# A change to a kernel

A Trainium2 kernel in raw Bass. Each change is traced through the code before it is run; then its result is given, and at the end why.

## The inputs

From the reference program:

~~~python
D_MODEL = 1024
BATCH = 1
SEQ = 1024
DEPTH = 2
DEC_BATCH = 8
DEC_SEQ = 4
PAST_LEN = 1024
PAGE_SIZE = 128
MIX_WIDTH = D_MODEL
M_HEADS = 4
M_DV = (MIX_WIDTH // 2) // M_HEADS
M_DK = M_DV // 2
M_WIDTH = M_HEADS * M_DV
M_CHUNK = 64
GATE_CAP = 15.0
A_HEADS = 4
A_NOPE = 128
A_ROPE = 64
A_DV = (MIX_WIDTH - M_WIDTH) // A_HEADS
A_WIDTH = A_HEADS * A_DV
Q_RANK = 384
KV_RANK = 256
LAT_DIM = KV_RANK + A_ROPE
ROPE_THETA = 10000.0
Q_BLOCK = 128
D_FF = 2816
CONV_W = 3
PLE_DIM = 256
EPS = 1e-6
IN_SIZES = (M_HEADS * M_DK, M_HEADS * M_DK, M_WIDTH, M_WIDTH, M_HEADS, M_HEADS, Q_RANK, KV_RANK, A_ROPE)
kernel_name = 'hymba_mlstm_mla_convffn_step'
~~~

The reference program's inputs, by name, type and shape:

~~~text
x_prompt: float32 [1, 1024, 1024]
x_sample: float32 [8, 4, 1024]
p_prompt: float32 [2, 1, 1024, 256]
p_sample: float32 [2, 8, 4, 256]
cache_mla: float32 [2, 80, 128, 320]
state_mlstm_C: float32 [2, 8, 4, 64, 128]
state_mlstm_n: float32 [2, 8, 4, 64]
state_mlstm_m: float32 [2, 8, 4]
state_ffn_conv: float32 [2, 8, 2, 5632]
page_table: int32 [8, 8]
norm_mix: float32 [2, 1024]
w_in: float32 [2, 1024, 2248]
m_gate_bias: float32 [2, 2, 4]
m_norm: float32 [2, 4, 128]
mla_q_norm: float32 [2, 384]
mla_w_uq: float32 [2, 384, 768]
mla_kv_norm: float32 [2, 256]
mla_w_uk: float32 [2, 256, 4, 128]
mla_w_uv: float32 [2, 256, 4, 128]
w_out: float32 [2, 1024, 1024]
norm_ffn: float32 [2, 1024]
ffn_w_up: float32 [2, 1024, 5632]
ffn_conv: float32 [2, 3, 5632]
ffn_conv_b: float32 [2, 5632]
ffn_w_down: float32 [2, 2816, 1024]
ple_norm: float32 [2, 1024]
ple_w_gate: float32 [2, 1024, 1024]
ple_w_proj: float32 [2, 256, 1024]
final_norm: float32 [1024]
~~~

## The kernel

This version passes the check below. Parts that the changes do not touch are left out, as marked.

~~~python
import contextlib
import math
from contextlib import ExitStack
import numpy as np
import concourse.bass as bass
from concourse import mybir
F32 = mybir.dt.float32
F32R = mybir.dt.float32r
I32 = mybir.dt.int32
ALU = mybir.AluOpType
ACT = mybir.ActivationFunctionType
AXX = mybir.AxisListType.X
P = 128
D_MODEL, SEQ, DEPTH = 1024, 1024, 2
DEC_BATCH, DEC_SEQ, PAGE, N_PAGES = 8, 4, 128, 8
M_HEADS, M_DK, M_DV = 4, 64, 128
A_HEADS, A_NOPE, A_ROPE, A_DV = 4, 128, 64, 128
Q_RANK, KV_RANK = 384, 256
# ... lines 19 to 21 left out
NS = DEC_BATCH * DEC_SEQ
NT = SEQ + NS
NC = 3
CH = NT // NC
TT = SEQ // P + 1
NTP = TT * P
JW = 2048
# ... lines 29 to 33 left out
KW, VW = KV_RANK + RW, KV_RANK
MW = KW + VW
PW = N_PAGES * MW
C_ID, C_PERM, C_ONE, C_ST, C_QK, C_SEL = 0, P, 2 * P, 3 * P, 4 * P, 5 * P
# ... lines 38 to 45 left out
V_CB = V_CW + 2 * FT * CONV_W
# ... lines 47 to 49 left out
M_KR = M_CKV + 2 * NT
M_CATM = M_KR + NT
M_CATA = M_CATM + 4 * NT
M_QR = M_CATA + 4 * NT
# ... lines 54 to 57 left out
M_V = M_CQ + 3 * NT
# ... lines 59 to 62 left out
M_CQH = M_SSQ + 4 * TT + 4
M_UQ = M_CQH + 3 * NT
M_CS = M_UQ + 2 * 768 + 4 * 768
M_SQ = M_CS + 2 * NT
M_KROT = M_SQ + 2304
# ... lines 68 to 74 left out
    def at(self, word, name, shape, dt=F32):
        assert word % 8 == 0 and word + math.prod(shape[1:]) <= SLAB, name
        return self.nc.alloc_sbuf_tensor_at(name, shape, dt, offset=self.base + 4 * word)
# ... lines 78 to 107 left out
    ph = Phase(nc, names)
# ... lines 109 to 111 left out
class Chain:
    def __init__(self, eng, sem, base=0):
        self.eng, self.sem, self.base, self.n = eng, sem, base, 0
    def __call__(self, instruction):
        self.n += 1
        instruction.then_inc(self.sem, 1)
        self.eng.wait_ge(self.sem, self.base + self.n)
RING = dict(stage_loaded=2, hi_made=1, lo_made=1)
class WeightRing:
    def __init__(self, take, ph, name, slots=2, stages=None, width=JW, take_parts=None):
        self.ph = ph
# ... lines 123 to 126 left out
    def load(self, sp, j, src, width, slot=None, half=None, free=None):
# ... lines 128 to 133 left out
    def hi(self, act, j, width, used=None, slot=None, half=None, dst=None):
        slot = j % 2 if slot is None else slot
        half = j // self.stages if half is None else half
        staged = slot % self.stages
        act.wait_ge(self.ph["stage_loaded"][staged], (half + 1) * 16)
        if used is not None:
            act.wait_ge(*used)
        dst = self.parts[:, slot] if dst is None else dst
        act.activation(dst[:, 0, 0:width], self.stage[:, staged, 0:width], ACT.Copy).then_inc(self.ph["hi_made"], 1)
    def lo(self, dve, j, width, slot=None, dst=None):
        slot = j % 2 if slot is None else slot
        dve.wait_ge(self.ph["hi_made"], j + 1)
        dst = self.parts[:, slot] if dst is None else dst
        dve.tensor_tensor(dst[:, 1, 0:width], self.stage[:, slot % self.stages, 0:width], dst[:, 0, 0:width].bitcast(F32),
                          ALU.subtract).then_inc(self.ph["lo_made"], 1)
# ... lines 149 to 155 left out
        self.cos_sin = op["cos_sin"]
# ... lines 157 to 176 left out
        self.lat_out = op["lat_out"]
# ... lines 178 to 181 left out
def ds1(i):
    return bass.ds(i, 1)
def chunk(c):
    return slice(c * CH, (c + 1) * CH)
NORM = dict(sum_made=1, rt_made=1, rb_made=1, spread_done=1, spread_made=1, hf_made=1, nhi_made=1, nlo_made=1)
def token_tile(c):
    at = c * P if c < TT - 1 else NT - P
    return slice(at, at + P)
class Norm:
    def __init__(self, take, ph, core, name, source, scaled_to, gain, out=None):
        self.ph, self.core, self.source, self.scaled_to = ph, core, source, scaled_to
        self.gain, self.out = gain, out
        self.columns = take(f"{name}_norm_columns", [P, 2, TT])
    def sums(self, pe):
        for c in range(TT):
            mm = pe.matmul(self.core.psum[:, 0, c:c + 1], self.core.norm[:, token_tile(c)],
                           self.core.ones[:, 0:1], start=(c == 0), stop=True, skip_group_check=True)
        mm.then_inc(self.ph["sum_made"], 1)
# ... lines 200 to 206 left out
    def spread(self, pe):
        pe.wait_ge(self.ph["rb_made"], 1)
        for c in range(TT):
            tr = pe.transpose(self.core.psum[:, 1 + c // 4, c % 4 * P:(c % 4 + 1) * P],
# ... lines 211 to 213 left out
    def keep(self, act):
        for i in range(3):
            act.wait_ge(self.ph["spread_done"], i + 1)
            src = self.core.psum[:, 1 + i, :] if i < 2 else self.core.psum[:, 3, P - NS:P]
            dst = self.core.norm[:, 512 * i:512 * (i + 1)] if i < 2 else self.core.norm[:, SEQ:NT]
            act.activation(dst, src, ACT.Copy).then_inc(self.ph["spread_made"], 1)
    def scale(self, dve, k):
        dve.scalar_tensor_tensor(self.scaled_to(k), self.source(k), self.gain[:, k:k + 1], self.core.norm[:],
                                 ALU.mult, ALU.mult).then_inc(self.ph["hf_made"], 1)
# ... lines 223 to 230 left out
class Squares:
    def __init__(self, take, ph, core, name):
        self.ph, self.core = ph, core
        self.sq = take(f"{name}_squares", [P, 2, CH])
    def square(self, act, X, g):
# ... lines 236 to 238 left out
        dst = self.core.norm[:, chunk(c)] if t == 0 else self.sq[:, g % 2, :]
        act.activation(dst, X[:, t, chunk(c)], ACT.Square).then_inc(self.ph["sq_made"], 1)
    def add(self, dve, g):
# ... lines 242 to 248 left out
def first_squares(nc, core):
    with ExitStack() as st:
        take = core.slab.bump(0)
        X = take("x_first", [P, KX, NT])
        ph, block = st.enter_context(phase(nc, **SQUARES, x_loaded=KX, x_stored=KX))
        squares = Squares(take, ph, core, "first")
# ... lines 255 to 277 left out
        ph, block = st.enter_context(phase(nc, **NORM, x_loaded=KX, y_stored=KX))
        norm = Norm(take, ph, core, "final_norm", lambda k: X[:, k, :], lambda k: X[:, k, :], gain)
# ... lines 280 to 303 left out
def first_job(pe, ph, ps, W, H, split, groups=2 * NC):
# ... lines 305 to 315 left out
MIX_TILES = [("last", 0), ("og", 0)], [("k", 0)], [("v", 0)], [("v", 1)], [("q", 0), ("q", 1)], \
# ... lines 317 to 326 left out
def mix_projection(nc, core, mem):
    l = core.l
    ckv, kr, cq, qT, kTM, vTM = mem.ckv, mem.kr, mem.cq, mem.qT, mem.kTM, mem.vTM
    rows, cwc, hS, ssq = mem.rows, mem.cwc, mem.hS, mem.ssq
# ... lines 331 to 334 left out
    JOBS = len(MIX_TILES)
    MIXED = START[5]
    B_D, B_A, B_S, B_KT, B_UPD, B_NUM = 3, 4, 5, 7, 7, 3
    with ExitStack() as st:
# ... lines 339 to 346 left out
        def view(at, n, pattern=None, rows_=P, **sizes):
# ... lines 348 to 353 left out
        kT = view(512, 512, "p (b h n) -> p b h n", b=2, h=2)
# ... lines 355 to 361 left out
        ig, lf, b_, m_ = (cq[0:4, i, :] if i < 3 else ckv[0:4, 0, :] for i in range(4))
        reset = ckv[0:4, 1, :]
        ph, block = st.enter_context(phase(
            nc, **RING, **NORM, mm_done=1, bank_free=1, og_stored=2, ones_made=1, x_loaded=XS,
# ... lines 366 to 372 stand in the diff
        ps = core.psum
        def bank(g):
            return g if g < 8 else (g - 8) % NB
# ... lines 376 to 378 left out
        def _(sp):
            def weights(j):
                ring.load(sp, j, core.w_in[ds1(l), j].rearrange("l p n -> (l p) n"), JW)
# ... lines 382 to 385 left out
            def out_gate(n):
                t, c = n // NC, n % NC
                g = next(g for g, (_, _, kind, tile, c_) in enumerate(GROUPS) if (kind, tile, c_) == ("og", t, c))
                sp.wait_ge(ph["bank_free"], g + 1)
                sp.dma_start(core.og_dram[:, t, chunk(c)], og[:, n % 2, :]).then_inc(ph["og_stored"][n % 2], 16)
# ... lines 391 to 395 left out
            sp.dma_start(m0[:], core.m_in[ds1(l)].rearrange("l h b -> (l h) b")).then_inc(ph["gates_loaded"], 16)
# ... lines 397 to 429 left out
        def _(dve):
# ... lines 431 to 502 left out
            def outputs(c):
# ... lines 504 to 513 left out
                for i in range(2):
                    dve.tensor_tensor(vTM[:, c, i::2, 0:M_DV], num[:, i, :, 0:M_DV],
                                      den[:, 1, i::2].unsqueeze(2).to_broadcast([P, 2, M_DV]),
                                      ALU.mult).then_inc(ph["h_made"], 1)
                dve.wait_ge(ph["qa_made"], 3 * (c + 1))
                for h in range(M_HEADS):
                    s = state[part(h), h // 2, :]
                    dve.scalar_tensor_tensor(s, s, last[part(h), c % 2, h:h + 1],
                                             ps[part(h), B_UPD, (h // 2) * DV1:(h // 2 + 1) * DV1],
                                             ALU.mult, ALU.add).then_inc(ph["state_made"], 1)
# ... lines 524 to 533 left out
            ring.lo(dve, 1, JW)
            gates_first()
            ring.lo(dve, 2, JW)
            gates_rest()
            core.gate_steps = gate_step.n
            ring.lo(dve, 3, JW)
            ring.lo(dve, 4, JW)
            gate_columns()
# ... lines 542 to 550 stand in the diff
        @block.scalar
        def _(act):
            n_og = 0
            def evacuate(g):
# ... lines 555 to 557 left out
                src = ps[:, bank(g), 0:CH]
                if kind == "last":
                    act.activation(gates[:, 0, chunk(c)], src[64:68], ACT.Copy)
                    act.activation(gates[:, 1, chunk(c)], src[96:100], ACT.Copy)
                    act.activation(kr[64:128, chunk(c)], src[0:64], ACT.Copy)
                    act.activation(kr[0:64, chunk(c)], src[0:64], ACT.Copy).then_inc(ph["bank_free"], 1)
                elif kind in TOKEN_MAJOR:
                    to, fro = (slice(0, P), slice(0, P)) if c < TT - 1 else (slice(0, NS), slice(P - NS, P))
                    src = ps[fro, bank(g), 0:256]
                    if kind == "k":
                        act.activation(kTM[to, c, :], src, ACT.Copy, scale=M_DK ** -0.5)\
                           .then_inc(ph["bank_free"], 1)
                    else:
                        act.activation(vTM[to, c, 2 * t:2 * t + 2, 0:M_DV],
                                       src.rearrange("p (h n) -> p h n", h=2), ACT.Copy)\
                           .then_inc(ph["bank_free"], 1)
                elif kind == "og":
                    if n_og >= 2:
                        act.wait_ge(ph["og_stored"][n_og % 2], 16 * (n_og // 2))
                    act.activation(og[:, n_og % 2, :], src, ACT.Copy).then_inc(ph["bank_free"], 1)
                    n_og += 1
                else:
                    dst = (qT if kind == "q" else cq if kind == "cq" else ckv)[:, t, chunk(c)]
                    act.activation(dst, src, ACT.Copy).then_inc(ph["bank_free"], 1)
# ... lines 582 to 585 left out
            def gate_logs():
# ... lines 587 to 589 left out
                act.activation(gates[:, 1, :], gates[:, 1, :], ACT.Exp, scale=-GATE_CAP).then_inc(ph["gate_act"], 1)
# ... lines 591 to 593 left out
            def gate_exps():
# ... lines 595 to 598 left out
                act.activation(cwr[64:68, 0:NT], m_, ACT.Exp, scale=-1.0).then_inc(ph["gate_act"], 1)
            def decays(c):
# ... lines 601 to 603 left out
                act.activation(kT[:, c % 2], ps[:, B_KT, 0:256].rearrange("p (h n) -> p h n", h=2),
                               ACT.Copy).then_inc(ph["kT_made"], 1)
                act.wait_ge(ph["dm_made"], c + 1)
                for h in range(M_HEADS):
                    ac = act.activation(dm[:, c % 2, h, :], dm[:, c % 2, h, :], ACT.Exp,
                                        bias=cwc[:, c, h:h + 1])
                ac.then_inc(ph["decay_made"], 1)
            def squares(c):
                act.wait_ge(ph["h_made"], 2 * (c + 1))
                for h in range(M_HEADS):
                    if c or h:
# ... lines 615 to 620 stand in the diff
            for k in range(KX):
                norm.high(act, k)
                if k == 4:
                    ring.hi(act, 1, JW)
# ... lines 625 to 629 left out
                    gate_exps()
            act.wait_ge(ph["state_zeroed"], 2)
            act.wait_ge(ph["cwc_made"], 2)
# ... lines 633 to 638 stand in the diff
        @block.tensor
        def _(pe):
            def dense(g):
                j, i, kind, t, c = GROUPS[g]
                if g in START:
                    pe.wait_ge(ph["lo_made"], j + 1)
                if g >= 8:
                    pe.wait_ge(ph["bank_free"], evacuated_before(g))
                W = ring.parts[:, j % 2]
# ... lines 648 to 658 left out
            def gate_columns():
                pe.wait_ge(ph["gate_act"], 6)
                pe.wait_ge(ph["bank_free"], 8)
                for c in range(TT):
                    tr = pe.transpose(ps[:, B_D + c // 5, (c % 5) * 96:(c % 5) * 96 + 96],
                                      cwr[:, c * P:(c + 1) * P], core.ident[0:96, 0:96])
                    if c in (4, 8):
                        tr.then_inc(ph["gate_tr"], 1)
            def spread(c):
# ... lines 668 to 678 left out
                for hp in range(2):
                    tr = pe.transpose(ps[:, B_KT, hp * P:(hp + 1) * P], kTM[:, c, hp * P:(hp + 1) * P],
# ... lines 681 to 712 left out
            pe.wait_ge(ph["lo_made"], 1)
# ... lines 714 to 728 left out
def mla_prepare(nc, core, mem):
    l = core.l
    at = core.slab.at
    C = SEQ // P
    ckv, kr, cq, qT, kTM, vTM = mem.ckv, mem.kr, mem.cq, mem.qT, mem.kTM, mem.vTM
    rows, cwc, hS, ssq = mem.rows, mem.cwc, mem.hS, mem.ssq
    catm, qn, qr, kn, vt = mem.cat, mem.qn, mem.qr, mem.kn, mem.vt
    latp = at(M_CATA, "lat_parts", [P, 2, 2, NT], F32R)
    cqh = at(M_CQH, "cq_high", [P, 3, NT], F32R)
    cql = at(M_CQ, "cq_low", [P, 3, NT], F32R)
    qrot = at(M_CQH, "q_rotated", [P, 2, NT])
    krot = at(M_KROT, "k_rotated", [P, NT])
# ... lines 741 to 749 stand in the diff
    kw = take("ks_weighted", [NS, 256])
    kT = take("ks_T", [P, 2, NS])
    dm = take("ds_in", [NS, 4, NS])
# ... lines 753 to 758 left out
    kwb = at(M_SQ, "ks_by_sequence", [NS, DEC_BATCH, 256])
    ukv = at(M_SQ, "ukv_stage", [P, JW])
    ukvp = at(M_V, "ukv_parts", [P, 2, JW], F32R)
    W = 3 * 256
# ... lines 763 to 769 stand in the diff
    ps = core.psum
# ... lines 771 to 777 stand in the diff
            state_made=1, sq_step=1, state_stored=1))
        ring = WeightRing(core.slab.bump(M_UQ), ph, "mla_queries", width=W)
        tok = slice(SEQ, NT)
        tiles = [(cq[:, i, :], V_QN + i, 0, cqh[:, i, :], cql[:, i, :]) for i in range(3)] + \
                [(ckv[:, i, :], V_KVN + i, 1, latp[:, 0, i, :], latp[:, 1, i, :]) for i in range(2)]
        def heads_of(c):
            return vTM[:, c, :, 0:M_DV] if c < C else hS[:]
        @block.sync
# ... lines 786 to 796 stand in the diff
            sp.dma_start(core.lat_out[ds1(l), :, 0:2, :].rearrange("l p k n -> (l p) k n"), ckv[:])\
              .then_inc(ph["lat_stored"], 16)
            sp.wait_ge(ph["roped"], 2)
            sp.dma_start(core.lat_out[ds1(l), 0:64, 2, :].rearrange("l p n -> (l p) n"), kr[0:64, :])\
              .then_inc(ph["lat_stored"], 16)
            sp.wait_ge(ph["upd_done"], DEC_BATCH)
            sp.dma_start(ukv[:], core.w_ukv[ds1(l)].rearrange("l p n -> (l p) n")).then_inc(ph["ukv_loaded"], 16)
            sp.wait_ge(ph["state_made"], DEC_BATCH * M_HEADS)
            sp.dma_start(core.state_s_out[ds1(l)].rearrange("l p b h n -> (l p) b h n"), c0[:])\
              .then_inc(ph["state_stored"], 16)
            sp.wait_ge(ph["lat_stored"], 32)
# ... lines 808 to 839 stand in the diff
        def _(pe):
            def spread():
                for i, base in ((0, 0), (1, 32)):
                    for h in range(M_HEADS):
                        pe.matmul(ps[:, B_A if i else B_ROW, h * NS:(h + 1) * NS],
# ... lines 845 to 855 stand in the diff
                for h in range(M_HEADS):
                    mm = pe.matmul(ps[0:NS, B_S + h % 2, (h // 2) * NS:(h // 2 + 1) * NS], kT[part(h), h // 2, :],
                                   qT[part(h), h // 2, tok], start=True, stop=True)
                mm.then_inc(ph["s_done"], 1)
            def sums(i, squares):
                for c in range(TT):
                    mm = pe.matmul(ps[:, B_SUM, 16 * i + c:16 * i + c + 1], squares[:, token_tile(c)],
                                   core.ones[:, 0:1], start=(c == 0), stop=True, skip_group_check=True)
                mm.then_inc(ph["sums_done"], 1)
            def inverse_rows(i):
                for c in range(TT):
                    out = ps[:, RB[i] + c // 4, c % 4 * P:(c % 4 + 1) * P] if c < TT - 1 else \
                        ps[:, TAIL[i][0], TAIL[i][1]:TAIL[i][1] + P]
                    tr = pe.transpose(out, rt[:, 1, i, c:c + 1].to_broadcast([P, P]), core.ident)
                tr.then_inc(ph["rb_done"], 1)
            def numerator(h):
                if h == 0:
                    pe.wait_ge(ph["c0_loaded"], 16)
                    pe.wait_ge(ph["step"], 9)
                out = ps[0:NS, B_S + h % 2, NUM_ + (h // 2) * DV1:NUM_ + (h // 2 + 1) * DV1]
                pe.matmul(out, sd[:, h, :], vTM[0:NS, C, h, :], start=True, stop=False)
                for b in range(DEC_BATCH):
                    mm = pe.matmul(out, qab[part(h), h // 2, b, :], c0[part(h), b, h // 2, :],
                                   start=False, stop=(b == DEC_BATCH - 1))
                if h == M_HEADS - 1:
                    mm.then_inc(ph["num_done"], 1)
            def update(b):
# ... lines 883 to 885 left out
                if b >= 2:
                    pe.wait_ge(ph["state_made"], M_HEADS * (b - 1))
# ... lines 888 to 905 left out
            def expand(e):
                n = UQ + e
                bank_wait(n)
                for k in range(2):
# ... lines 910 to 914 left out
                    else:
                        t = e - KN
                        w = [ukvp[:, i, 1024 + k * 512:1024 + (k + 1) * 512] for i in range(2)]
# ... lines 918 to 920 left out
            def heads_turned(c):
                pe.wait_ge(ph["hn_made"], c + 1)
                if c < 2:
                    pe.wait_ge(ph["scaled"], 5)
                else:
                    pe.wait_ge(ph["cat_made"], c - 1)
# ... lines 927 to 947 stand in the diff
            for k in range(3):
                pe.wait_ge(ph["alo_made"], k + 1)
                for n in range(NC):
                    queries(n, k)
            for n in range(UQ):
                if n >= NC:
                    if n % 6 == 0:
                        pe.wait_ge(ph["lo_made"], n // 6 + 1)
                    bank_wait(n)
                    for k in range(3):
                        queries(n, k)
                if 3 <= n < 3 + TT:
# ... lines 960 to 980 stand in the diff
                g = core.vec[:, gain:gain + 1]
                halves = src[:, 0:SEQ].rearrange("p (b n) -> p b n", b=2)
                dve.scalar_tensor_tensor(halves, halves, g, ps[:, RB[which]:RB[which] + 2, :], ALU.mult, ALU.mult)
                dve.scalar_tensor_tensor(src[:, SEQ:NT], src[:, SEQ:NT], g,
                                         ps[:, TAIL[which][0], TAIL[which][1] + P - NS:TAIL[which][1] + P],
                                         ALU.mult, ALU.mult)\
                   .then_inc(ph["scaled"], 1)
            def low(i):
                src, _, _, hi, lo = tiles[i]
                dve.wait_ge(ph["ahi_made"], i + 1)
                dve.tensor_tensor(lo, src, hi.bitcast(F32), ALU.subtract).then_inc(ph["alo_made"], 1)
            def state(b):
                dve.wait_ge(ph["upd_done"], b + 1)
                for h in range(M_HEADS):
                    s = c0[part(h), b, h // 2, :]
                    dve.scalar_tensor_tensor(s, s, last[part(h), h, b:b + 1],
                                             ps[part(h), B_S + b % 2, NUM_ + (h // 2) * DV1:NUM_ + (h // 2 + 1) * DV1],
                                             ALU.mult, ALU.add).then_inc(ph["state_made"], 1)
            def gated(c):
                n = P if c < C else NS
                dve.wait_ge(ph["otr_done"], c + 1)
                if c == 0:
                    dve.wait_ge(ph["og_made"], M_HEADS)
                for h in range(M_HEADS):
                    col = slice(c * P, c * P + n)
                    op = dve.scalar_tensor_tensor(catm[:, h, col], ps[:, B_OUT + c % 2, h * P:h * P + n],
# ... lines 1007 to 1020 stand in the diff
            a = ps[:, B_A, 0:4 * NS].rearrange("p (h n) -> p h n", h=4)
            for i in range(2):
                step(dve.tensor_tensor(qa[part(i)], a[part(i), i::2, :], qT[part(i), :, tok], ALU.mult))
            step(dve.tensor_copy(last[:], a[:, :, DEC_SEQ - 1::DEC_SEQ]))
            own = core.const[:, C_OWN:C_OWN + DEC_BATCH * NS].rearrange("p (b t) -> p b t", b=DEC_BATCH)
# ... lines 1026 to 1048 stand in the diff
            low(1)
            low(2)
            dve.wait_ge(ph["num_done"], 1)
            num = ps[0:NS, B_S:B_S + 2, NUM_:NUM_ + 2 * DV1].rearrange("p b (h n) -> p b h n", h=2)
            em = cwc[0:NS, C, 64:68].rearrange("p (h b) -> p b h", b=2)
            d = den[:, 0, :].rearrange("p (h b) -> p b h", b=2)
            step(dve.scalar_tensor_tensor(d, num[:, :, :, M_DV], -1.0, em, ALU.mult, ALU.max))
            step(dve.tensor_tensor(d, num[:, :, :, M_DV], d, ALU.max))
            step(dve.reciprocal(den[:, 1, :], den[:, 0, :]))
# ... lines 1058 to 1067 left out
            for c in range(C):
# ... lines 1069 to 1071 left out
                if c == 3:
                    ring.lo(dve, 2, W)
                if c == 4:
                    dve.wait_ge(ph["hrt_made"], 2)
                    dve.reciprocal(hrt[:, 1, 4 * C:4 * TT], hrt[:, 0, 4 * C:4 * TT]).then_inc(ph["hrs_made"], 1)
            gated(C)
# ... lines 1078 to 1085 stand in the diff
                if t == 0:
                    dve.wait_ge(ph["state_stored"], 16)
                dve.tensor_copy(vt[:, t, :], ps[:, n % NB, :]).then_inc(ph["vt_made"], 1)
        @block.scalar
        def _(act):
            def evacuate(n):
                act.wait_ge(ph["mm_done"], n + 1)
                if n < UQ:
                    t, c = n // NC, n % NC
                    dst = qr[:, t, chunk(c)] if t < 2 else qn[:, t - 2, chunk(c)]
                    act.activation(dst, ps[:, n % NB, 0:CH], ACT.Copy).then_inc(ph["bank_free"], 1)
                else:
                    e = n - UQ
                    act.activation(kn[:, e // 2, e % 2 * 512:(e % 2 + 1) * 512], ps[:, n % NB, :], ACT.Copy)\
                       .then_inc(ph["bank_free"], 1)
            def high(i):
# ... lines 1102 to 1129 stand in the diff
                    if n == 0:
                        act.wait_ge(ph["og_loaded"], 16)
                    act.activation(og[:, n, :], og[:, n, :], ACT.Sigmoid).then_inc(ph["og_made"], 1)
                if n == 5:
                    ring.hi(act, 2, W, (ph["mm_done"], 6))
                    act.wait_ge(ph["step"], 14)
                    for h in range(M_HEADS):
                        if h:
                            act.wait_ge(ph["sq_step"], h)
                        act.activation(junk[:], hS[0:NS, h, :], ACT.Square,
                                       accum_out=ssq[0:NS, 4 * C + h:4 * C + h + 1]).then_inc(ph["sq_step"], 1)
# ... lines 1141 to 1149 stand in the diff
def load_pages(sp, core, b, dst, loaded, keys=True, values=True):
    ids = [sp.value_load(core.page_ids[0:1, b * N_PAGES + j:b * N_PAGES + j + 1], min_val=0,
                         max_val=core.n_pool - 1) for j in range(N_PAGES)]
    lo, hi = 0 if keys else KW, MW if values else KW
    for j, page in enumerate(ids):
        src = core.cache[ds1(core.l), ds1(page), :, lo:hi].rearrange("l g p n -> (l g p) n")
        sp.dma_start(dst[:, j * MW + lo:j * MW + hi], src).then_inc(loaded, 16)
def mla_prompt(nc, core, kr, qn, qr, kn, vt, cat, pages):
    with ExitStack() as st:
# ... lines 1159 to 1162 left out
        ph, block = st.enter_context(phase(
            nc, s_done=1, masked=1, max_step=1, neg_made=1,
            exp_done=1, rec_step=1, p_made=1, tr_done=1, pt_made=1, o_done=1, o_used=1, pages_loaded=1))
        ps = core.psum
# ... lines 1167 to 1176 left out
        def _(pe):
# ... lines 1178 to 1199 left out
            for n in range(len(blocks)):
# ... lines 1201 to 1205 left out
                for m, (_, j0, j1) in enumerate(groups[n]):
# ... lines 1207 to 1209 left out
                    for j in range(j0, j1):
                        tr = pe.transpose(ps[:, 4 + q % 2, (j - j0) * P:(j - j0 + 1) * P],
# ... lines 1212 to 1272 left out
def mla_sample(nc, core, ckv, kr, qn, qr, cat, pages):
    l = core.l
    RQ = 32
    with ExitStack() as st:
# ... lines 1277 to 1293 left out
        ph, block = st.enter_context(phase(
            nc, w_loaded=1, pages_loaded=5, latents_loaded=3, zeroed=1, ql_done=1, q_made=1,
            new_done=1, new_made=1, s_done=1, stepd=1, exp_done=1, tr_done=1, pt_made=1, o_done=1,
            o_made=1, oT_done=1, oT_made=1, ha_done=1, ha_made=1))
        ps = core.psum
# ... lines 1299 to 1315 left out
        def _(pe):
# ... lines 1317 to 1322 left out
            for r in range(2):
                tr = pe.transpose(ps[:, 6, r * P:(r + 1) * P], ckv[:, r, NT - P:NT], core.ident)
            tr.then_inc(ph["new_done"], 1)
            pe.wait_ge(ph["q_made"], 16)
            for gr in range(2):
                SB = 3 * gr
# ... lines 1329 to 1342 left out
                for k in range(3):
                    for q in range(4):
                        src = ckv[:, k, SEQ:NT] if k < 2 else kr[:, SEQ:NT]
# ... lines 1346 to 1354 left out
                for j in range(N_PAGES):
                    tr = pe.transpose(ps[:, 6 + j // 4, (j % 4) * P:(j % 4 + 1) * P],
# ... lines 1357 to 1372 left out
                for r in range(2):
                    tr = pe.transpose(ps[:, SB + 2, r * P:(r + 1) * P], o[:, r * P:(r + 1) * P], core.ident)
# ... lines 1375 to 1383 left out
        def _(act):
# ... lines 1385 to 1398 left out
            for gr in range(2):
                SB = 3 * gr
# ... lines 1401 to 1420 left out
        def _(dve):
            step = Chain(dve, ph["stepd"])
            for gr in range(2):
                SB = 3 * gr
# ... lines 1425 to 1444 left out
        ph, block = st.enter_context(phase(nc, **RING, **SQUARES, x_loaded=1, chi_made=1, clo_made=1, mm_done=1,
                                           x_made=1))
        take = core.slab.bump(M_QR, X_AT)
        catp = Halves(*(take(f"heads_{part_}", [P, KX, NT], F32R) for part_ in ("high", "low")))
        squares = Squares(take, ph, core, "out_projection")
        ring = WeightRing(take, ph, "out_projection")
        ps = core.psum
# ... lines 1452 to 1525 left out
        ph, block = st.enter_context(phase(
            nc, **RING, **NORM, **SQUARES, hist_loaded=1, zeroed=1, mm_done=1, u_free=1, x_made=1, conv_step=1,
            tail_made=1, silu_made=1, g_made=1, ghi_made=1, glo_made=1, tail_stored=1))
        ring = WeightRing(sb, ph, "conv_ffn")
        squares = Squares(sb, ph, core, "conv_ffn")
        norm = Norm(sb, ph, core, "conv_ffn", lambda k: X[:, k, :], lambda k: t[:, k % 2, :],
                    core.vec[:, V_FFN:V_FFN + KX], H)
        ps = core.psum
# ... lines 1534 to 1747 left out
def layer_embedding(nc, core, X):
    l = core.l
    with ExitStack() as st:
# ... lines 1751 to 1756 left out
        ph, block = st.enter_context(phase(nc, **RING, **NORM, **SQUARES, p_loaded=1, phi_made=1, plo_made=1,
                                           mm_done=1, sg_made=1, prod_made=1, x_made=1, x_stored=1))
        ring = WeightRing(sb, ph, "layer_embedding")
        squares = Squares(sb, ph, core, "layer_embedding")
        norm = Norm(sb, ph, core, "layer_embedding", lambda k: X[:, k, :], lambda k: pf[:, k % 2, :],
                    core.vec[:, V_PLE:V_PLE + KX], H)
        ps = core.psum
# ... lines 1764 to 1833 left out
        def _(pe):
# ... lines 1835 to 1845 left out
            pe.wait_ge(ph["lo_made"], 1)
            for g in range(4):
                projection(g)
            pe.wait_ge(ph["lo_made"], 2)
            first_job(pe, ph, ps, ring.parts[:, 1], H, ph["nlo_made"], groups=4)
            for g in range(4, KX * NC):
                j, t, c = g // 6 + 1, g // NC, g % NC
                if g % 6 == 0:
                    pe.wait_ge(ph["lo_made"], j + 1)
# ... lines 1855 to 1862 left out
def load_phase(nc, pairs):
    with phase(nc, copied=1) as (ph, block):
        @block.sync
        def _(sp):
            for dst, src in pairs:
                sp.dma_start(dst, src).then_inc(ph["copied"], 16)
            sp.wait_ge(ph["copied"], 16 * len(pairs))
class MixTensors:
    def __init__(self, slab):
        at = slab.at
        self.ckv = at(M_CKV, "ckv", [P, 2, NT])
# ... lines 1874 to 1879 stand in the diff
        self.kn = at(M_KN, "a_k", [P, A_HEADS, SEQ])
        self.vt = at(M_VT, "a_v", [P, SEQ // P, A_HEADS * A_DV])
        self.cq = at(M_CQ, "cq", [P, 3, NT])
        self.vTM = at(M_V, "m_v", [P, TT, M_HEADS, DV1])
        self.rows = at(M_ROWS, "m_rows", [64, NT])
        self.cwc = at(M_CWC, "m_columns", [P, TT, 96])
        self.hS = at(M_HS, "m_h_sample", [P, M_HEADS, M_DV])
        self.ssq = at(M_SSQ, "m_ssq", [P, 4 * TT])
def build_program(nc, operands, n_pool):
    core = Core(operands)
    core.n_pool = n_pool
    core.x_dram = nc.dram_tensor("x_residual", (P, KX, NT), F32).ap()
    core.og_dram = nc.dram_tensor("out_gate", (P, 4, NT), F32).ap()
    with ExitStack() as whole:
        def keep(stack, name, shape, dt=F32):
            return stack.enter_context(nc.sbuf_tensor(name, shape, dt))
        core.psum = whole.enter_context(nc.psum_tensor("psum", [P, 8, 512], F32))
        core.const = keep(whole, "constants", [P, C_N])
        core.vec = keep(whole, "vectors", [P, V_N])
        core.norm = keep(whole, "norm", [P, NT])
        final = keep(whole, "final_gain", [P, KX])
        core.page_ids = keep(whole, "page_ids", [1, DEC_BATCH * N_PAGES], I32)
        core.slab = Slab(nc, whole)
        core.ident = core.const[:, C_ID:C_ID + P]
        core.ones = core.const[:, C_ONE:C_ONE + P]
        core.one_col = core.const[:, C_ONE:C_ONE + 1]
        core.eps = core.const[:, C_EPS:C_EPS + 1]
# ... lines 1907 to 1909 left out
        with nc.Fori(0, DEPTH) as l:
            core.l = l
            load_phase(nc, [(core.vec[:], core.vec_in[ds1(l)].rearrange("l p n -> (l p) n"))])
            mem = MixTensors(core.slab)
# ... lines 1914 to 1956 left out
def tiles(w, width):
    L, K, N = w.shape
# ... lines 1959 to 1965 left out
def kernel(**inputs):
# ... lines 1967 to 1969 left out
    L = DEPTH
    const, cos_sin, reset = shape_constants()
# ... lines 1972 to 1992 left out
    for at, name in ((V_MIX, "norm_mix"), (V_FFN, "norm_ffn"), (V_PLE, "ple_norm"), (V_QN, "mla_q_norm"),
                     (V_KVN, "mla_kv_norm")):
# ... lines 1995 to 2004 left out
    C = w["state_mlstm_C"].reshape(L, DEC_BATCH, 2, 2, M_DK, M_DV)
# ... lines 2006 to 2060 left out
~~~

## The check

Each version is built for the chip and then run in the instruction-level simulator with its race detector on. The run must end, and the outputs must be finite and agree with the reference within bounds. A version can fail by a data race, a semaphore race, a deadlock, NaN or inf, wrong values, a read of memory that it has not written, or a refusal by the build. The simulator fills memory that was never written with NaN and refuses most reads of bytes that still belong to an earlier tile.

## Change 1, to the kernel above

~~~diff
--- before.py
+++ after.py
@@ -366,7 +366,7 @@
             gates_loaded=1, gate_act=1, gate_dve=1, gate_tr=1, gate_zeroed=1, m_ready=1, m_stored=1, cwc_made=1,
             state_zeroed=1, bcast_done=1, kT_done=1, s_done=1, num_done=1, upd_done=1, kT_made=1,
             dm_made=1, decay_made=1, qa_made=1, sd_made=1, kw_made=1, den_step=1, h_made=1,
-            state_made=1, sq_step=1, state_stored=1))
+            state_made=1, sq_step=1, state_stored=1, lsq_made=1, lsq_added=1))
         norm = Norm(sb, ph, core, "mix_projection", lambda k: xs[:, k % XS, :],
                     lambda k: xs[:, k % XS, :], core.vec[:, V_MIX:V_MIX + KX], H)
         ring = WeightRing(slab.bump(M_QR, M_QK), ph, "mix_projection", stages=1, take_parts=slab.bump(M_KN, M_CQ))
@@ -542,9 +542,17 @@
             ring.lo(dve, 5, JW)
             ring.lo(dve, 6, JW)
             dve.wait_ge(ph["cwc_made"], 2)
+            def latent_squares(c):
+                total = (core.norm, core.norm, mem.sqk)[c - 4]
+                dve.wait_ge(ph["lsq_made"], (2, 3, 5)[c - 4])
+                if c == 5:
+                    dve.wait_ge(ph["lsq_added"], 1)
+                dve.tensor_tensor(total[:], total[:], mem.sqt[:], ALU.add).then_inc(ph["lsq_added"], 1)
             for c in range(NCK):
                 decays(c)
                 decayed_scores(c)
+                if 4 <= c < 7:
+                    latent_squares(c)
                 outputs(c)
                 if c in (1, 3):
                     ring.lo(dve, 7 + c // 2, JW)
@@ -615,6 +623,18 @@
                         act.wait_ge(ph["sq_step"], M_HEADS * c + h)
                     act.activation(junk, vTM[:, c, h, 0:M_DV], ACT.Square,
                                    accum_out=ssq[:, 4 * c + h:4 * c + h + 1]).then_inc(ph["sq_step"], 1)
+            def latent_squares(c):
+                if c == 4:
+                    act.wait_ge(ph["lo_made"], JOBS)
+                    pairs = (core.norm, cq[:, 0, :]), (mem.sqt, cq[:, 1, :])
+                elif c == 5:
+                    act.wait_ge(ph["lsq_added"], 1)
+                    pairs = (mem.sqt, cq[:, 2, :]),
+                else:
+                    act.wait_ge(ph["lsq_added"], 2)
+                    pairs = (mem.sqk, ckv[:, 0, :]), (mem.sqt, ckv[:, 1, :])
+                for dst, latent in pairs:
+                    act.activation(dst[:], latent, ACT.Square).then_inc(ph["lsq_made"], 1)
             norm.root(act)
             norm.keep(act)
             ring.hi(act, 0, JW)
@@ -633,6 +653,8 @@
             for c in range(NCK):
                 evacuate(MIXED + 3 * c)
                 decays(c)
+                if 4 <= c < 7:
+                    latent_squares(c)
                 evacuate(MIXED + 3 * c + 1)
                 evacuate(MIXED + 3 * c + 2)
                 squares(c)
@@ -741,9 +763,6 @@
     cs = at(M_CS, "rope_cos_sin", [P, 2, NT])
     hrt = at(M_KROT + NT, "h_rms", [P, 2, 4 * TT])
     rt = at(M_KROT + NT + 72, "mla_rt", [P, 2, 2, TT])
-    sqa, sqb = (at(M_SQ + NT * i, f"squares_q{i}", [P, NT]) for i in range(2))
-    sqc, sk0, sk1 = (at(M_CATM + NT * i, name, [P, NT]) for i, name in enumerate(("squares_q2", "squares_k0",
-                                                                                  "squares_k1")))
     og = at(M_KN, "og_all", [P, 4, NT])
     take = core.slab.bump(M_KN + 4 * NT)
     c0 = take("state_sample", [P, DEC_BATCH, 2, DV1])
@@ -763,7 +782,8 @@
     UQ, KN, VT = 18, 8, 8
     NB = 3
     B_ROW, B_S, B_SUM, B_OUT = 3, 4, 6, 6
-    B_A, KT_ = 7, 8 * NS
+    B_A, B_KT = 7, 5
+    TURN = 12
     NUM_ = P
     RB = (0, 6)
     TAIL = (2, 0), (B_ROW, 3 * P)
@@ -771,7 +791,7 @@
     with ExitStack() as st:
         ph, block = st.enter_context(phase(
             nc, **RING, cs_loaded=1, og_loaded=1, c0_loaded=1, ukv_loaded=1, ukv_hi=1, ukv_lo=1,
-            sq_made=1, sqq_step=1, sqk_step=1, sums_done=1, rt_made=1, rs_made=1, rb_done=1, scaled=1,
+            sums_done=1, rt_made=1, rs_made=1, rb_done=1, scaled=1,
             ahi_made=1, alo_made=1, mm_done=1, bank_free=1, vt_made=1, rot_done=1, rope_step=1, roped=1,
             lat_stored=1, hrt_made=1, hrs_made=1, hn_made=1, otr_done=1, og_made=1, cat_made=1,
             kT_done=1, kT_made=1, s_done=1, step=1, decay_made=1, num_done=1, kwb_made=1, upd_done=1,
@@ -786,11 +806,11 @@
         def _(sp):
             def uq(j):
                 ring.load(sp, j, core.w_uq[ds1(l), j].rearrange("l p n -> (l p) n"), W)
-            sp.dma_start(cs[:], core.cos_sin).then_inc(ph["cs_loaded"], 16)
             uq(0)
             sp.dma_start(c0[:], core.state_in[ds1(l)].rearrange("l p b h n -> (l p) b h n"))\
               .then_inc(ph["c0_loaded"], 16)
             uq(1)
+            sp.dma_start(cs[:], core.cos_sin).then_inc(ph["cs_loaded"], 16)
             sp.dma_start(og[:], core.og_dram).then_inc(ph["og_loaded"], 16)
             uq(2)
             sp.wait_ge(ph["scaled"], 5)
@@ -808,32 +828,18 @@
             sp.wait_ge(ph["state_stored"], 16)
         @block.gpsimd
         def _(pool):
-            sqq_step = Chain(pool, ph["sqq_step"])
-            pool.wait_ge(ph["sq_made"], 2)
-            sqq_step(pool.tensor_tensor(sqa[:], sqa[:], sqb[:], ALU.add))
-            pool.wait_ge(ph["sq_made"], 3)
-            sqq_step(pool.tensor_tensor(sqa[:], sqa[:], sqc[:], ALU.add))
             def roped(src, rotated, rotations, n):
                 pool.wait_ge(ph["rot_done"], rotations)
                 pool.tensor_tensor(src, src, cs[:, 0, :], ALU.mult).then_inc(ph["roped"], 1)
                 pool.wait_ge(ph["roped"], n)
                 pool.wait_ge(ph["rope_step"], rotations)
                 pool.tensor_tensor(src, src, rotated, ALU.add).then_inc(ph["roped"], 1)
-            def normed(c):
-                pool.wait_ge(ph["hrs_made"], 1 if c < C else 2)
-                pool.tensor_tensor(heads_of(c), heads_of(c),
-                                   hrt[:, 1, 4 * c:4 * c + 4].unsqueeze(2).to_broadcast([P, 4, P]),
-                                   ALU.mult).then_inc(ph["hn_made"], 1)
             pool.wait_ge(ph["step"], 1)
-            pool.wait_ge(ph["sums_done"], 2)
             for b in range(DEC_BATCH):
                 pool.tensor_scalar(kwb[:, b, :], kw[:], core.const[0:NS, C_BM + b:C_BM + b + 1],
                                    1.0, ALU.mult, ALU.mult).then_inc(ph["kwb_made"], 1)
-            for c in range(C):
-                normed(c)
             pool.wait_ge(ph["cs_loaded"], 16)
             roped(kr[:], krot[:], NC, 1)
-            normed(C)
             for t in range(2):
                 roped(qr[:, t, :], qrot[:, t, :], NC * (t + 2), 2 * t + 3)
         @block.tensor
@@ -845,11 +851,16 @@
                                   core.const[base:base + 4, C_SEL + h * P:C_SEL + (h + 1) * P],
                                   rows[base:base + 4, tok], start=True, stop=True)
                 for hp in range(2):
-                    tr = pe.transpose(ps[:, B_SUM, KT_ + hp * NS:KT_ + (hp + 1) * NS],
+                    tr = pe.transpose(ps[:, B_KT, hp * NS:(hp + 1) * NS],
                                       kTM[0:NS, C, hp * P:(hp + 1) * P], core.ident[0:NS, 0:NS])
                 tr.then_inc(ph["kT_done"], 1)
-            def rotated(src, bank, c):
-                pe.matmul(ps[:, bank, 0:CH], core.const[:, C_PERM:C_PERM + P], src[:, chunk(c)],
+            def rotated(i):
+                src = (kr, qr[:, 0, :], qr[:, 1, :])[i // NC]
+                if i >= NC:
+                    pe.wait_ge(ph["bank_free"], i + 1 - NC)
+                if i >= 2:
+                    pe.wait_ge(ph["rope_step"], i - 1)
+                pe.matmul(ps[:, B_ROW + i % 2, 0:CH], core.const[:, C_PERM:C_PERM + P], src[:, chunk(i % NC)],
                           start=True, stop=True).then_inc(ph["rot_done"], 1)
             def scores():
                 pe.wait_ge(ph["kT_made"], 1)
@@ -927,21 +938,16 @@
                 for h in range(M_HEADS):
                     tr = pe.transpose(ps[:, B_OUT + c % 2, h * P:(h + 1) * P], heads_of(c)[:, h, :], core.ident)
                 tr.then_inc(ph["otr_done"], 1)
+            sums(0, core.norm)
+            sums(1, mem.sqk)
             spread()
-            for c in range(NC):
-                rotated(kr, c, c)
             scores()
-            pe.wait_ge(ph["sqk_step"], 3)
-            sums(1, sk0)
-            pe.wait_ge(ph["sqq_step"], 2)
-            sums(0, sqa)
-            numerator(0)
             pe.wait_ge(ph["rs_made"], 1)
-            pe.wait_ge(ph["rope_step"], NC)
+            inverse_rows(0)
+            pe.wait_ge(ph["rs_made"], 2)
             pe.wait_ge(ph["step"], 5)
-            for i in range(2):
-                inverse_rows(i)
-            for h in range(1, M_HEADS):
+            inverse_rows(1)
+            for h in range(M_HEADS):
                 numerator(h)
             pe.wait_ge(ph["lo_made"], 1)
             pe.wait_ge(ph["scaled"], 3)
@@ -960,21 +966,20 @@
                     heads_turned(n - 3)
                 if n < DEC_BATCH:
                     update(n)
+                if n >= TURN:
+                    if n == TURN:
+                        pe.wait_ge(ph["scaled"], 5)
+                        pe.wait_ge(ph["state_made"], DEC_BATCH * M_HEADS)
+                    rotated(n - TURN)
             pe.wait_ge(ph["ukv_lo"], 1)
             pe.wait_ge(ph["alo_made"], 5)
             for e in range(KN + VT):
                 expand(e)
-                if e < 2 * NC:
-                    if e == 0:
-                        pe.wait_ge(ph["bank_free"], 2 * NC)
-                        pe.wait_ge(ph["state_made"], DEC_BATCH * M_HEADS)
-                    if e >= 2:
-                        pe.wait_ge(ph["rope_step"], NC + e - 1)
-                    rotated(qr[:, e // NC, :], B_ROW + e % 2, e % NC)
+                if e < NC:
+                    rotated(2 * NC + e)
         @block.vector
         def _(dve):
             step = Chain(dve, ph["step"])
-            sqk_step = Chain(dve, ph["sqk_step"])
             def scale(i):
                 src, gain, which, _, _ = tiles[i]
                 dve.wait_ge(ph["rb_done"], 1 + which)
@@ -1007,14 +1012,19 @@
                                                   core.vec[:, V_MN + h:V_MN + h + 1], og[:, h, col],
                                                   ALU.mult, ALU.mult)
                 op.then_inc(ph["cat_made"], 1)
-            def turned(n, bank, dst, c):
-                dve.wait_ge(ph["rot_done"], n + 1)
-                dve.tensor_tensor(dst[:, chunk(c)], ps[:, bank, 0:CH], cs[:, 1, chunk(c)], ALU.mult)\
+            def turned(i):
+                dst, c = (krot, qrot[:, 0, :], qrot[:, 1, :])[i // NC], i % NC
+                dve.wait_ge(ph["rot_done"], i + 1)
+                dve.tensor_tensor(dst[:, chunk(c)], ps[:, B_ROW + i % 2, 0:CH], cs[:, 1, chunk(c)], ALU.mult)\
                    .then_inc(ph["rope_step"], 1)
             step(dve.tensor_tensor(kw[:].rearrange("p (h n) -> p h n", h=4),
                                    kTM[0:NS, C, :].rearrange("p (h n) -> p h n", h=4),
                                    cwc[0:NS, C, 32:36].unsqueeze(2).to_broadcast([NS, 4, 64]), ALU.mult))
-            sqk_step(dve.tensor_tensor(sk0[:], ckv[:, 0, :], ckv[:, 0, :], ALU.mult))
+            dve.wait_ge(ph["hrt_made"], 1)
+            dve.reciprocal(hrt[:, 1, 0:4 * C], hrt[:, 0, 0:4 * C]).then_inc(ph["hrs_made"], 1)
+            for i in range(2):
+                dve.wait_ge(ph["rt_made"], i + 1)
+                dve.reciprocal(rt[:, 1, i], rt[:, 0, i]).then_inc(ph["rs_made"], 1)
             dve.wait_ge(ph["kT_done"], 1)
             mask = core.const[0:NS, C_MS:C_MS + NS].unsqueeze(1).to_broadcast([NS, 4, NS])
             step(dve.tensor_tensor(dm[:], ps[0:NS, B_ROW, 0:4 * NS].rearrange("p (h n) -> p h n", h=4), mask, ALU.add))
@@ -1026,23 +1036,14 @@
             for hp in range(2):
                 step(dve.tensor_tensor(qab[:, hp], qa[:, hp, :].unsqueeze(1).to_broadcast([P, DEC_BATCH, NS]),
                                        own, ALU.mult))
-            sqk_step(dve.tensor_tensor(sk1[:], ckv[:, 1, :], ckv[:, 1, :], ALU.mult))
-            sqk_step(dve.tensor_tensor(sk0[:], sk0[:], sk1[:], ALU.add))
+            ring.lo(dve, 0, W)
+            scale(0)
             dve.wait_ge(ph["s_done"], 1)
             dve.wait_ge(ph["decay_made"], 1)
             for i in range(2):
                 step(dve.tensor_tensor(sd[:, i::2, :],
                                        ps[0:NS, B_S + i, 0:2 * NS].rearrange("p (h n) -> p h n", h=2),
                                        dm[:, i::2, :], ALU.mult))
-            dve.wait_ge(ph["cs_loaded"], 16)
-            for c in range(NC):
-                turned(c, c, krot, c)
-            dve.wait_ge(ph["hrt_made"], 1)
-            dve.reciprocal(hrt[:, 1, 0:4 * C], hrt[:, 0, 0:4 * C]).then_inc(ph["hrs_made"], 1)
-            dve.wait_ge(ph["rt_made"], 2)
-            dve.reciprocal(rt[:, 1], rt[:, 0]).then_inc(ph["rs_made"], 1)
-            scale(0)
-            ring.lo(dve, 0, W)
             scale(1)
             low(0)
             scale(2)
@@ -1078,8 +1079,9 @@
             dve.wait_ge(ph["ukv_hi"], 1)
             dve.tensor_tensor(ukvp[:, 1, :], ukv[:], ukvp[:, 0, :].bitcast(F32), ALU.subtract)\
                .then_inc(ph["ukv_lo"], 1)
-            for n in range(2 * NC):
-                turned(NC + n, B_ROW + n % 2, qrot[:, n // NC, :], n % NC)
+            dve.wait_ge(ph["cs_loaded"], 16)
+            for i in range(3 * NC):
+                turned(i)
             for t in range(VT):
                 n = UQ + KN + t
                 dve.wait_ge(ph["mm_done"], n + 1)
@@ -1102,28 +1104,33 @@
                 src, _, _, hi, _ = tiles[i]
                 act.wait_ge(ph["scaled"], i + 1)
                 act.activation(hi, src, ACT.Copy).then_inc(ph["ahi_made"], 1)
-            for i, dst in enumerate((sqa, sqb)):
-                act.activation(dst[:], cq[:, i, :], ACT.Square).then_inc(ph["sq_made"], 1)
+            def normed(c):
+                act.wait_ge(ph["hrs_made"], 1 if c < C else 2)
+                for h in range(M_HEADS):
+                    ac = act.activation(heads_of(c)[:, h, :], heads_of(c)[:, h, :], ACT.Copy,
+                                        scale=hrt[:, 1, 4 * c + h:4 * c + h + 1])
+                ac.then_inc(ph["hn_made"], 1)
+            act.activation(hrt[:, 0, 0:4 * C], ssq[:, 0:4 * C], ACT.Sqrt, bias=core.eps, scale=1.0 / M_DV)\
+               .then_inc(ph["hrt_made"], 1)
+            for i, d in enumerate((Q_RANK, KV_RANK)):
+                act.wait_ge(ph["sums_done"], i + 1)
+                act.activation(rt[:, 0, i, :], ps[:, B_SUM, 16 * i:16 * i + TT], ACT.Sqrt, bias=core.eps,
+                               scale=1.0 / d).then_inc(ph["rt_made"], 1)
             act.wait_ge(ph["kT_done"], 1)
-            act.activation(kT[:], ps[:, B_SUM, KT_:KT_ + 2 * NS].rearrange("p (h n) -> p h n", h=2),
+            act.activation(kT[:], ps[:, B_KT, 0:2 * NS].rearrange("p (h n) -> p h n", h=2),
                            ACT.Copy).then_inc(ph["kT_made"], 1)
-            act.activation(sqc[:], cq[:, 2, :], ACT.Square).then_inc(ph["sq_made"], 1)
+            ring.hi(act, 0, W)
             act.wait_ge(ph["step"], 2)
             for h in range(M_HEADS):
                 ac = act.activation(dm[:, h, :], dm[:, h, :], ACT.Exp, bias=cwc[0:NS, C, h:h + 1])
             ac.then_inc(ph["decay_made"], 1)
-            act.activation(hrt[:, 0, 0:4 * C], ssq[:, 0:4 * C], ACT.Sqrt, bias=core.eps, scale=1.0 / M_DV)\
-               .then_inc(ph["hrt_made"], 1)
-            act.wait_ge(ph["sums_done"], 2)
-            for i, d in enumerate((Q_RANK, KV_RANK)):
-                act.activation(rt[:, 0, i, :], ps[:, B_SUM, 16 * i:16 * i + TT], ACT.Sqrt, bias=core.eps,
-                               scale=1.0 / d).then_inc(ph["rt_made"], 1)
-            ring.hi(act, 0, W)
             for i in range(3):
                 high(i)
             ring.hi(act, 1, W)
             for n in range(UQ):
                 evacuate(n)
+                if n < C:
+                    normed(n)
                 if n in (2, 3):
                     high(n + 1)
                 if n < M_HEADS:
@@ -1141,9 +1148,12 @@
                     act.wait_ge(ph["sq_step"], M_HEADS)
                     act.activation(hrt[:, 0, 4 * C:4 * TT], ssq[:, 4 * C:4 * TT], ACT.Sqrt, bias=core.eps,
                                    scale=1.0 / M_DV).then_inc(ph["hrt_made"], 1)
-            act.wait_ge(ph["ukv_loaded"], 16)
-            act.wait_ge(ph["otr_done"], C)
-            act.activation(ukvp[:, 0, :], ukv[:], ACT.Copy).then_inc(ph["ukv_hi"], 1)
+                if n == C:
+                    normed(C)
+                if n == TURN:
+                    act.wait_ge(ph["ukv_loaded"], 16)
+                    act.wait_ge(ph["otr_done"], C)
+                    act.activation(ukvp[:, 0, :], ukv[:], ACT.Copy).then_inc(ph["ukv_hi"], 1)
             act.wait_ge(ph["cat_made"], TT)
             for e in range(KN):
                 evacuate(UQ + e)
@@ -1874,6 +1884,8 @@
         self.kr = at(M_KR, "k_rope", [P, NT])
         self.cat = at(M_CATM, "heads_out", [P, KX, NT])
         self.qr = at(M_QR, "a_q_rope", [P, 2, NT])
+        self.sqk = at(M_QR, "kv_squares", [P, NT])
+        self.sqt = at(M_QR + NT, "one_square", [P, NT])
         self.qT = at(M_QK, "m_q", [P, 2, NT])
         self.kTM = at(M_QK + 2 * NT, "m_k", [P, TT, 256])
         self.qn = at(M_QK, "a_q_nope", [P, A_HEADS, NT])
~~~

### Trace

1. Hunks in order.
 - Mix phase: semaphores `lsq_made` and `lsq_added` are added. DVE and ACT each get `latent_squares(c)` for c = 4, 5, 6, on `core.norm`, `mem.sqk` and `mem.sqt`.
 - `mla_prepare`: the square buffers at M_SQ and M_CATM go. `KT_` in bank 6 becomes `B_KT` = 5. `TURN = 12` is added. `sq_made`, `sqq_step` and `sqk_step` go.
 - SP: the `cs` load moves later.
 - Pool: the square sums and `normed` go, and the `sums_done` wait goes with them.
 - PE: `sums` come first, from `core.norm` and `sqk`. `kT` goes to bank 5. `inverse_rows(0)` and `(1)` are split. `rotated(i)` uses banks 3 and 4 from n = 12.
 - DVE: the reciprocals come earlier and are split per i. `turned(i)` covers nine chunks after `ukv_lo`.
 - ACT: `normed(c)` is added, the root loop waits on `sums_done` per i, and the `ukvp` copy moves to n == 12.
 - `MixTensors`: `sqk` is at M_QR and `sqt` at M_QR+NT.

2. Mix semaphores. At c=4 ACT writes `core.norm` and `sqt`, so `lsq_made` = 2. DVE waits 2, adds, and `lsq_added` = 1. At c=5 ACT waits 1 and rewrites `sqt` (made 3). DVE waits 3 and added 1, then adds (added 2). At c=6 ACT waits 2 and writes `sqk` and `sqt` (made 5). DVE waits 5 and adds. Every reuse of `sqt` follows the add that read it, and no threshold can be met by another increment.

3. Do `sqk`/`sqt` overwrite the weight stage, which is `slab.bump(M_QR, M_QK)` with `stages=1`? The last reader is `ring.lo` of the last job, run by DVE at c=3 as `7 + c // 2` = 8. ACT opens c=4 with `act.wait_ge(ph["lo_made"], JOBS)`. The printed lo calls number nine (0 to 8). DVE's reads of `core.norm` for the scaling come before the last of those lo calls too. DVE reaches lo 8 after `outputs(3)`, and ACT had already waited for that chunk's `h_made` in `squares(3)`. The hi of job 8 stands in left-out lines. No cycle shows.

4. Are the squared latents complete? At c=4 ACT has evacuated groups MIXED to MIXED+12, four whole tiles; at c=6, six tiles. The tile order is in left-out lines, so nothing is concluded. The sequence c=4, 5, 6 suits an order with the latents first.

5. `mla_prepare`, PE start. `sums(0, core.norm)` writes `ps[:, 6, 0:9]`, nine matmuls with `start` only at c=0, and the last raises `sums_done` to 1. `sums(1, mem.sqk)` follows with no wait and writes `ps[:, 6, 16:25]`. Its start clears the bank's written-bits but not its data. Each column gets one matmul, so values are right: columns 17 to 24 find clear bits and are overwritten.

6. Who reads bank 6 meanwhile? The new ACT loop has `act.wait_ge(ph["sums_done"], i + 1)` and then reads `ps[:, B_SUM, 16 * i:16 * i + TT]`. For i=0 it waits for 1 only and reads columns 0 to 8 of bank 6. After that increment PE still issues nine matmuls into columns 16 to 24 of the same bank, on all 128 partitions. Does anything hold PE? Between the two `sums` calls there is no `pe.wait_ge`. Does anything hold ACT past `sums_done` 2? Before the loop it has only one Sqrt of `ssq`, which waits on no PE work. The removed line was `act.wait_ge(ph["sums_done"], 2)`, ahead of both reads. The bytes are disjoint, but the Trainium skill's PSUM page says engines must be kept apart by bank and quadrant, not by address: a TensorE write beside a ScalarE read in one bank raises a collision, disjoint columns included. This pair is unordered. The finding stays open as a bank conflict.

7. Other banks. `kT` transposes write bank 5 columns 0 to 63. Scores for odd h write bank 5 only after `kT_made`, so ACT has read it. `spread` writes banks 3 and 7. `inverse_rows(0)` writes 0, 1 and 2, which are fresh. `inverse_rows(1)` writes 6, 7 and the tail of 3. It follows `rs_made` 2 (so both roots are read) and `step` 5, where DVE has finished `dm` from bank 3 and `last` from bank 7. Steps: kw 1, dm 2, qa 3 and 4, last 5, qab 6 and 7, sd 8 and 9. `numerator(0)` waits 9, so banks 4 and 5 are read first. These close.

8. Early deadlock question. DVE waits `hrt_made` 1, then `rt_made` 1 and 2. ACT needs only `sums_done` for these. Then ACT needs `kT_done` (PE `spread`, no waits of its own) and `step` 2. DVE's `scale(0)` needs `rb_done` 1, which PE reaches after scores and `rs_made` 1. There is no cycle.

9. `normed` on ACT. At n = c it scales `heads_of(c)` for c = 0 to 7, and PE turns head c at n = c+3 after `hn_made` c+1. At n = 8, `normed(8)` waits `hrs_made` 2, from DVE at c == 4 after `hrt_made` 2. That trip depends on early turned heads, for which ACT has already supplied `hn_made`, so it can advance. PE turns c=8 at n=11. The scale operand is one [P, 1] column per head, which ACTIVATE takes as a pointer.

10. `ukvp` lies over `vTM` at M_V. ACT writes it after `otr_done` 8, so heads 0 to 7 have been transposed. The decode chunk starts at word 8·516 = 4128, beyond the 4096 words of `ukvp`. The load over `kwb` waits for `upd_done` 8. Closed.

11. Rotation. PE at n = 12 to 17 does i = 0 to 5, and e = 0 to 2 does i = 6 to 8. Bank 3 or 4 is taken after `scaled` 5 and all 32 `state_made`. Reuse waits `rope_step` i−1: i=2 waits 1, i=8 waits 7. `qr` sources wait `bank_free` i−2: i=3 waits 1, i=8 waits 6. Does `qrot` at M_CQH overwrite `cqh` while queries still read it? Rotation i=3 follows the query of n=15 (chunk 0) and its result goes to chunk 0; i=4 follows n=16 (chunk 1); i=5 follows n=17. Matmuls complete in program order, so each `rot_done` closes the reads of that chunk. Tile 1 comes after all queries.

12. Could PE stop at n=14 on `rope_step` 1? DVE gets there after `gated(C)` (PE n=11) and `ukv_hi` (ACT at n=12, `ukv_loaded` following `upd_done` 8 at n=7). All of these come earlier, so no cycle. `qr` shares M_QR with `sqk`; ACT writes it at n=0 after `sums_done` 2. Closed.

13. Weighing. The scheduling of the rest holds wherever the lines are printed. One pair is left: PE's second `sums` into bank 6 against ACT's read of the first, with nothing ordering them. It is met at the start of `mla_prepare`, in layer 0. Whether it is reported turns on the detector treating a bank as the unit. The check's list includes bank conflicts, so the forecast is a data race of that kind, with a pass if only bytes or observed overlap count.

Verdict before the run: it fails with a data race (chance of passing: 42 in 100).

### Result

The version failed with a data race.

~~~text
PsumBankConflict: PSUM bank conflict (core 0): Activation READ(psum) and the earlier PE WRITE(psum) both use PSUM bank 6, partitions 0-31, and nothing orders them: the earlier instruction is PE instruction #1765 and engine Activation is only synchronized with PE instructions through #1756.
Prior Instruction I-3220 :  PE Matmult out=[dt.float32@psum_set+3096:[[4096, 128], [1, 1]]] in=[dt.float32@constants_set+256:[[1513, 128], [1, 1]], dt.float32@kv_squares_315_set+928:[[1056, 128], [1, 128]]] start_tensor_calc=False stop_tensor_calc=True tile_size=(128, 128) tile_position=(0, 0)  update:S[sums_done_0]++1
Current Instruction I-3919 : ACT Activation wait:S[sums_done_0]>=1 out=[dt.float32@mla_rt_3109_set:[[36, 128], [1, 9]]] in=[dt.float32@psum_set+3072:[[4096, 128], [1, 9]], dt.float32@constants_set+1512:[[1513, 128], [1, 1]], 0.0026041666666666665, 0] func=ActivationFunctionType.Sqrt  update:S[rt_made_0]++1
~~~

## Trying a fix

Step 6 found it: in bank 6, ACT I-3919's `sums_done` wait for 1 covers PE only through #1756; `sums(1, mem.sqk)` ends at #1765. Both reads need 2. Step 12 omitted SP's `roped` 2 wait before the `ukv` load, which closes a separate cycle; both are mended.

~~~diff
--- before.py
+++ after.py
@@ -817,9 +817,9 @@
             sp.dma_start(core.lat_out[ds1(l), :, 0:2, :].rearrange("l p k n -> (l p) k n"), ckv[:])\
               .then_inc(ph["lat_stored"], 16)
+            sp.wait_ge(ph["upd_done"], DEC_BATCH)
+            sp.dma_start(ukv[:], core.w_ukv[ds1(l)].rearrange("l p n -> (l p) n")).then_inc(ph["ukv_loaded"], 16)
             sp.wait_ge(ph["roped"], 2)
             sp.dma_start(core.lat_out[ds1(l), 0:64, 2, :].rearrange("l p n -> (l p) n"), kr[0:64, :])\
               .then_inc(ph["lat_stored"], 16)
-            sp.wait_ge(ph["upd_done"], DEC_BATCH)
-            sp.dma_start(ukv[:], core.w_ukv[ds1(l)].rearrange("l p n -> (l p) n")).then_inc(ph["ukv_loaded"], 16)
             sp.wait_ge(ph["state_made"], DEC_BATCH * M_HEADS)
             sp.dma_start(core.state_s_out[ds1(l)].rearrange("l p b h n -> (l p) b h n"), c0[:])\
@@ -1113,6 +1113,6 @@
             act.activation(hrt[:, 0, 0:4 * C], ssq[:, 0:4 * C], ACT.Sqrt, bias=core.eps, scale=1.0 / M_DV)\
                .then_inc(ph["hrt_made"], 1)
+            act.wait_ge(ph["sums_done"], 2)
             for i, d in enumerate((Q_RANK, KV_RANK)):
-                act.wait_ge(ph["sums_done"], i + 1)
                 act.activation(rt[:, 0, i, :], ps[:, B_SUM, 16 * i:16 * i + TT], ACT.Sqrt, bias=core.eps,
                                scale=1.0 / d).then_inc(ph["rt_made"], 1)
~~~

At `sums_done` 2 every bank-6 sum has ended, and `inverse_rows(1)` waits for both roots. Unmoved, the `ukv` load would wait for `roped` 2, hence `rot_done` 3; `rotated(2)` waits for `rope_step` 1, and DVE's `turned(0)` follows `ukv_hi`, which needs that load. After the move it needs only `upd_done` 8, which also frees `kwb`. `lat_stored` still totals 32. Left-out lines may hide another race, so a pass is likely but not certain. Chance of passing: 77 in 100.

The patched version passed the check.

The run confirms that both hunks together pass; it was not run on a chip. The bank conflict is cured by order, with the old wait for 2 restored. That gives up the overlap of the first root with the second `sums`; putting the two groups in separate banks could keep it, if the second bank is free at that point. The `kr` store now waits behind the `ukv` load. The try's "it needs only `upd_done` 8" is too strong: the moved load still stands behind SP's earlier wait for `scaled` 5, which does not depend on `ukv`. No run tested the SP hunk alone, and that `upd_done` 8 frees `kwb` rests partly on left-out lines of `update`.

## Why change 1 failed

The rule that decides the case is that two engines are kept apart by bank and quadrant, disjoint columns included. It comes from the message and the Trainium skill's PSUM page. On a chip an overlap raises an error and corrupts reads. Before the change, one wait for both groups of sums stood ahead of both root reads of bank 6.

The second rule is that a queue starts nothing behind a wait that has not been met, so a load must not stand behind a wait that needs the load's own data. In the kernel before the change `roped` 2 did not depend on `ukv`, since `turned` for `krot` came early on DVE. The change put it behind `ukv_hi`. That is a deadlock by the code, not run.

The trace in hindsight. Step 6 decided it; the message settles step 13's doubt whether the detector counts by bank. Step 12 is false: "All of these come earlier, so no cycle". It overlooked SP's wait for `roped` 2 ahead of the `ukv` load. Step 13's "One pair is left" and "The scheduling of the rest holds" are false for that reason: a second fault remained, a deadlock (not run), which the patched version removes. Step 13's "The check's list includes bank conflicts" is also false: the printed list names a data race and not a bank conflict, and it is the result that counts the `PsumBankConflict` as a data race. Step 3's "The printed lo calls number nine (0 to 8)" is false too: the printed calls are 1 to 8, eight of them, and call 0 is not printed. Step 4 rested on left-out lines and concluded nothing from them.

To carry over. When one wait for two matmul groups is split into a wait per group, check whether a later group writes the PSUM bank and quadrants that the read of an earlier group uses; if so, that write and that read must still be ordered. When work moves behind a load, check every earlier wait on the queue that issues that load.
